# A change to a kernel

A Trainium2 kernel in raw Bass. Each change is traced through the code before it is run; then its result is given, and at the end why.

## The inputs

From the reference program:

~~~python
D_MODEL = 1024
BATCH = 1
SEQ = 512
DEPTH = 2
N_MIXERS = 2
N_SSD_LAYERS = (DEPTH + 1) // 2
N_DSA_LAYERS = DEPTH // 2
EPS = 1e-6
SSD_EXPAND = 2
SSD_D_INNER = SSD_EXPAND * D_MODEL
SSD_HEAD_DIM = 64
SSD_HEADS = SSD_D_INNER // SSD_HEAD_DIM
SSD_GROUPS = 8
SSD_HEADS_PER_GROUP = SSD_HEADS // SSD_GROUPS
SSD_STATE = 128
SSD_CONV = 4
SSD_CHUNK = 128
SSD_GN = SSD_GROUPS * SSD_STATE
SSD_CONV_DIM = SSD_D_INNER + 2 * SSD_GN
SSD_PROJ = SSD_D_INNER + SSD_CONV_DIM + SSD_HEADS
ATT_HEADS = 16
ATT_KV_HEADS = 4
ATT_Q_PER_KV = ATT_HEADS // ATT_KV_HEADS
ATT_HEAD_DIM = 64
IDX_HEADS = 8
IDX_HEAD_DIM = 64
TOPK_MAX = 256
Q_BLOCK = 128
DSA_Q_END = ATT_HEADS * ATT_HEAD_DIM
DSA_K_END = DSA_Q_END + ATT_KV_HEADS * ATT_HEAD_DIM
DSA_V_END = DSA_K_END + ATT_KV_HEADS * ATT_HEAD_DIM
DSA_QI_END = DSA_V_END + IDX_HEADS * IDX_HEAD_DIM
DSA_KI_END = DSA_QI_END + IDX_HEAD_DIM
DSA_PROJ = DSA_KI_END + IDX_HEADS
MOE_GROUPS = 4
MOE_EXPERTS_PER_GROUP = 4
MOE_TOPK = 2
~~~

The reference program's inputs, by name, type and shape:

~~~text
x: float32 [1, 512, 1024]
c: float32 [1, 1024]
ada_w: float32 [2, 1024, 6144]
ada_b: float32 [2, 6144]
norm_mix: float32 [2, 1024]
norm_ffn: float32 [2, 1024]
ssd_w_in: float32 [1, 1024, 6176]
ssd_conv_w: float32 [1, 4, 4096]
ssd_conv_b: float32 [1, 4096]
ssd_dt_bias: float32 [1, 32]
ssd_a_log: float32 [1, 32]
ssd_d: float32 [1, 32]
ssd_norm: float32 [1, 2048]
ssd_w_out: float32 [1, 2048, 1024]
dsa_w_in: float32 [1, 1024, 2120]
dsa_q_norm: float32 [1, 64]
dsa_k_norm: float32 [1, 64]
dsa_w_out: float32 [1, 1024, 1024]
moe_w_group: float32 [2, 1024, 4]
moe_b_group: float32 [2, 4]
moe_w_expert: float32 [2, 1024, 16]
moe_b_expert: float32 [2, 16]
moe_w1: float32 [2, 16, 1024, 256]
moe_w3: float32 [2, 16, 1024, 256]
moe_w2: float32 [2, 16, 256, 1024]
~~~

## The kernel

This version passes the check below. Parts that the changes do not touch are left out, as marked.

~~~python
from contextlib import ExitStack
import numpy as np
import concourse.bass as bass
from concourse import mybir
F32 = mybir.dt.float32
I32 = mybir.dt.int32
ALU = mybir.AluOpType
ACT = mybir.ActivationFunctionType
AX = mybir.AxisListType
P = 128
D = 1024
SEQ = 512
NT = SEQ // P
KD = D // P
# ... lines 15 to 17 left out
DI = 2048
G = 8
HEADS = 32
HD = 64
NS = 128
GC = DI // G
JH = HEADS // G
OFF_Z, OFF_X, OFF_B, OFF_C, OFF_DT = 0, DI, 2 * DI, 2 * DI + G * NS, 2 * DI + 2 * G * NS
CT = DI // P
CONV_TILES = (DI + 2 * G * NS) // P
GW = 2 * GC + 2 * NS
# ... lines 29 to 40 left out
OVER = 2 * SEQ // (HALF + 1)
NB = NP + OVER
OVER_AT = tuple(range(HALF, SEQ, P))
ADA_SLOT = KD * D
EXPERT_SLOT = KD * 2 * FH + 2 * D
PER_USE = {
    "n_sq": NT, "n_rs": 1, "n_xn": NT, "n_col": 1, "n_tr": KD, "n_ev0": KD // 2, "n_ev1": KD // 2,
# ... lines 48 to 51 left out
}
BY_LAYER = ("pe_t", "t_ev0", "t_ev1", "pe_h", "a_mt", "d_hid", "pe_ht", "a_ht", "pe_o", "d_yo",
            *(f"y_stored_{i}" for i in range(2)), *(f"exp13_{s}" for s in range(6)), *(f"exp2_{s}" for s in range(6)))
# ... lines 55 to 61 stand in the diff
}
CREDIT = ("pe_df", "pe_st", "pe_yt", "d_bt", "a_ex", "a_yn", "a_ye", "d_skip", "d_cb", "d_w", "d_y", "d_st", "d_mu",
          "d_ad", "p_y")
def build(nc, t):
    with ExitStack() as ctx:
# ... lines 67 to 69 left out
        def sem(name):
            if name.split(".")[0] not in BY_LAYER:
                name = name.split(".")[0]
            name = SECOND_LIFE.get(name, (name, 0))[0]
            if name not in sems:
                sems[name] = ctx.enter_context(nc.semaphore(name.replace(".", "_l")))
            return sems[name]
        def count(name, value):
            base, _, use = name.partition(".")
            if use and base in BY_LAYER:
                value = value + SECOND_LIFE.get(name, (name, 0))[1]
            elif use:
                value = value + (int(use) - (base == "x_up")) * PER_USE[base]
            return value + (base in CREDIT)
# ... lines 84 to 93 left out
            return (2 * (NP % 3) + ob) % 6
        def over_freed(ob):
            return NP - 3 + ob // 2 + 1 if ob < 6 else NP + ob - 6 + 1
# ... lines 97 to 102 stand in the diff
        bank = [ctx.enter_context(nc.psum_tensor(f"bank{i}", [P, 512], F32)) for i in range(8)]
        xn_dram = [nc.dram_tensor(f"xn_rows{l}", (SEQ, D), F32, kind="Internal").ap() for l in range(2)]
        y_dram = nc.dram_tensor("slot_rows", (NB * P, D), F32, kind="Internal").ap()
        x = sb("x_res", [P, NT, D])
        xn = sb("xn", [P, NT, D])
        wts = sb("wts", [P, 4 * EXPERT_SLOT])
        ident = sb("ident", [P, P])
        upto = sb("upto", [P, P])
        after = sb("after", [P, P])
        before = sb("before", [P, P])
        causal = sb("causal", [P, P])
        ones = sb("ones", [P, P])
        fold = sb("fold", [P, 32])
# ... lines 116 to 122 left out
        cond = sb("cond", [P, KD])
        modcol = sb("modcol", [P, 12, KD])
        adab = sb("adab", [P, 12, KD])
        normw = sb("normw", [P, 4, KD])
        acol = sb("acol", [P, 4, KD])
# ... lines 128 to 132 left out
        class Carve:
            def __init__(self):
                self.at = 0
            def __call__(self, *shape, dt=F32):
                n = int(np.prod(shape))
                v = work[:, self.at:self.at + n]
                self.at += n
                assert self.at <= 18944, self.at
# ... lines 141 to 147 left out
        xn_flat = xn[:].rearrange("p t d -> p (t d)")
# ... lines 149 to 151 left out
        hT = hT_flat.rearrange("p (k t) -> p k t", k=KD)
        cv = Carve()
        yT = cv(CT, SEQ)
        zs = [cv(NT, GC) for _ in range(2)]
        upad_at = cv.at
        upad = [cv(516) for _ in range(2)]
        cacc = [cv(SEQ) for _ in range(2)]
        th = [cv(SEQ) for _ in range(2)]
        xdt, skip, xd, yb, yn, zt, state = (cv(GC) for _ in range(7))
        decay, wmat = cv(JH, P), cv(JH, P)
        btok, cbm = cv(P), cv(P)
        tria = [cv(JH, P) for _ in range(2)]
        dtw = xd.rearrange("p (k h) -> p k h", h=HEADS)
        s1, s2 = (v.rearrange("p (t h) -> p t h", h=HEADS) for v in (btok, cbm))
        dt, aa, acs, ea, dte, s3 = (cv(NT, HEADS) for _ in range(6))
# ... lines 167 to 172 stand in the diff
        gn_w = [cv(2) for _ in range(2)]
        yss, yrs = cv(1), cv(1)
        gatebc0 = zs[0].rearrange("p a b -> p (a b)")
        xbcT = [xn_flat[:, i * 2048:(i + 1) * 2048].rearrange("p (a b) -> p a b", b=SEQ) for i in range(2)]
        mv = Carve()
        xg = [mv(D) for _ in range(2)]
# ... lines 179 to 181 left out
        yo = [mv(D) for _ in range(2)]
        yg = [[slot[4][:, (2 * i + c) * D:(2 * i + c + 1) * D] for c in range(2)] for i in range(2)] + [
            xg, [v.rearrange("p k t -> p (k t)") for v in xgT]]
        gatebc = mv(D)
# ... lines 186 to 206 left out
        low_w2 = work[:, 18944 - EXPERT_SLOT - 2 * D:18944 - EXPERT_SLOT]
        assert mv.at <= 18944 - EXPERT_SLOT - 2 * D, mv.at
# ... lines 209 to 230 left out
        gatebc1 = av(D)
# ... lines 232 to 236 left out
        down_parts.insert(4, low_w2)
        w13 = [s.rearrange("p (w k f) -> p w k f", w=2, k=KD) for s in up_parts]
        w2s = [s.rearrange("p (k n) -> p k n", k=2) for s in down_parts]
# ... lines 240 to 245 stand in the diff
        wqi = wts[:, 4096:8192].rearrange("p (k f) -> p k f", k=KD)
        wo_dsa = ada_buf.rearrange("p (c n) -> p c n", c=KD)
        w_in = t["ssd_w_in"][0].rearrange("(p k) n -> p k n", k=KD)
        ada_d = t["ada_w"].rearrange("l (p k) (j n) -> l j p k n", k=KD, j=6)
        dsa_in = t["dsa_w_in"][0].rearrange("(p k) n -> p k n", k=KD)
        def bc(ap, n):
            return ap.unsqueeze(2).broadcast_to([ap.shape[0], ap.shape[1], n])
        def rep(ap, n):
            return ap.unsqueeze(1).broadcast_to([ap.shape[0], n, ap.shape[1]])
        def row_bc(ap, n):
            return ap.rearrange("(o n) -> o n", o=1).broadcast_to([P, n])
# ... lines 257 to 263 left out
        def _(sp):
            def load_ada(i, buf, s):
                sp.dma_start(buf, ada_d[i // 6, i % 6]).then_inc(s, 16)
            def load_group(g, par):
                s = sem(f"group_w{par}")
                for dst, col, n in ((0, OFF_X, GC), (GC, OFF_B, NS), (GC + NS, OFF_C, NS), (GC + 2 * NS, OFF_Z, GC)):
                    sp.dma_start(gw[par][:, :, dst:dst + n], w_in[:, :, bass.DynSlice(g * n + col, n)]).then_inc(s, 16)
            sp.dma_start(x[:], t["x"][0].rearrange("(t p) d -> p t d", p=P)).then_inc(sem("x_in"), 16)
            for n in range(2):
                for q in range(4):
                    sp.dma_start(ada[n][:, 2 * q:2 * q + 2], ada_d[0, n][:, 2 * q:2 * q + 2]).then_inc(sem(f"ada_first{n}{q}"), 16)
            load_group(0, 0)
            load_group(1, 1)
            sp.wait_ge(sem("pe_ada"), 1)
            load_ada(2, ada[0], sem("ada_in"))
            def ssd_loads(g, par, last):
# ... lines 280 to 282 left out
                sp.wait_ge(sem("pe_ad"), g + 1)
                load_ada(g + 3, ada[0], sem("ada_in"))
# ... lines 285 to 287 left out
            def load_expert(l, e, s):
                for i, w in enumerate(("moe_w1", "moe_w3")):
                    src = t[w][l].rearrange("e (p k) f -> e p k f", k=KD)[bass.DynSlice(e, 1)].rearrange("o p k f -> (o p) k f")
                    sp.dma_start(w13[s][:, i], src).then_inc(sem(f"exp13_{s}.{l}"), 16)
            def load_w2(l, e, s):
                src = t["moe_w2"][l].rearrange("e (p k) n -> e p k n", k=2)[bass.DynSlice(e, 1)].rearrange("o p k n -> (o p) k n")
                sp.dma_start(w2s[s], src).then_inc(sem(f"exp2_{s}.{l}"), 16)
            for g in range(G):
# ... lines 296 to 303 left out
                if g == 0:
                    for n in range(0, OVER * P, SEQ):
                        rows = min(SEQ, OVER * P - n)
                        sp.dma_start(y_dram[NP * P + n:NP * P + n + rows, :], t["x"][0, 0:rows, :]).then_inc(sem("rows_set"), 16)
# ... lines 308 to 310 left out
            load_ada(11, ada[0], sem("ada_in"))
# ... lines 312 to 318 left out
            def moe_loads(l):
# ... lines 320 to 323 left out
                sp.wait_ge(sem(f"n_tr.{1 + 2 * l}"), count(f"n_tr.{1 + 2 * l}", KD))
# ... lines 325 to 374 left out
        def _(pool):
# ... lines 376 to 398 left out
            def norm(i):
                pool.wait_ge(sem(f"n_sq.{i}"), count(f"n_sq.{i}", NT))
                pool.tensor_scalar(rstd[:, i], ssq[:, i], 1.0 / D, EPS, ALU.mult, ALU.add)
                pool.drain()
                pool.tensor_tensor(rstd[:, i], rstd[:, i], expo[:, 0:NT], ALU.pow).then_inc(sem(f"n_rs.{i}"), 1)
# ... lines 404 to 419 left out
            def step(g, j, par, last):
# ... lines 421 to 426 left out
                if j < NT - 1:
# ... lines 428 to 430 left out
                    pool.tensor_tensor(xd.rearrange("p (h d) -> p h d", d=HD), xdt.rearrange("p (h d) -> p h d", d=HD),
                                       bc(dte[:, j, bass.DynSlice(g * JH, JH)], HD), ALU.mult).then_inc(sem("p_xd"), 1)
# ... lines 433 to 436 left out
                pool.tensor_tensor(yb, yb, zs[par][:, j], ALU.mult).then_inc(sem("p_y"), 1)
# ... lines 438 to 455 left out
            def moe(l):
                norm(1 + 2 * l)
# ... lines 458 to 460 left out
                def gather(b):
                    if due(2 * (b - 1)):
                        pool.wait_ge(sem(f"pe_t.{l}"), count(f"pe_t.{l}", 2 * (b - 1)))
                    pool.indirect_dma_start(xg[b % 2], None, xn_dram[l],
                                            bass.IndirectOffsetOnAxis(ap=idx[:, b:b + 1], axis=0)).then_inc(sem(f"gath{l}_{b % 2}"), 16)
# ... lines 466 to 479 left out
                for tt in range(NT):
                    for c in range(2):
                        pool.indirect_dma_start(yg[tt][c], None, y_dram,
                                                bass.IndirectOffsetOnAxis(ap=sloti[:, c, tt:tt + 1], axis=0)
# ... lines 484 to 486 left out
            norm(2)
# ... lines 488 to 493 left out
        @block.tensor
        def _(pe):
# ... lines 496 to 513 stand in the diff
            def gate(i, banks):
                for k in range(KD):
                    last = pe.matmul(bank[banks[k // 4]][:, (k % 4) * P:(k % 4 + 1) * P],
                                     modcol[:, 3 * i + 2, k:k + 1].broadcast_to([P, P]), ident[:], start=True, stop=True)
                    if k % 4 == 3:
                        last.then_inc(sem(f"pe_gate.{i}"), 1)
            def narrow(parts_bank, w):
                for k in range(KD):
                    cols = slice(32 * (k % 4), 32 * (k % 4) + 32)
                    last = pe.matmul(parts_bank[cols, :], w[:, k, :], hT[:, k, :], start=(k < 4), stop=(k >= 4))
                last.then_inc(sem("pe_parts"), 1)
            def narrow_sum(n, out, parts, cols):
                pe.wait_ge(sem("a_parts"), n)
                width = cols.stop - cols.start
                for tt in range(NT):
                    last = pe.matmul(out[:, tt * width:(tt + 1) * width], parts[:, tt * P:(tt + 1) * P], fold[:, cols],
# ... lines 530 to 545 stand in the diff
            def project_x(gn, par, j):
                n = gn * NT + j
                if due(n - 1):
                    pe.wait_ge(sem("a_xe"), n - 1)
                for k in range(KD):
                    last = mm(bank[j % 2][:], gw[par][:, k, j * P:(j + 1) * P], hT[:, k, :], k, KD)
                last.then_inc(sem("pe_x"), 1)
            def project_z(gn, par, j):
# ... lines 554 to 556 left out
                for k in range(KD):
                    last = mm(bank[2][:, 0:GC], hT[:, k, j * P:(j + 1) * P],
                              gw[par][:, k, 2 * GC:], k, KD)
                last.then_inc(sem("pe_z"), 1)
            def scan_in(g, par, j):
# ... lines 562 to 566 left out
                cols = slice(j * P, (j + 1) * P)
# ... lines 568 to 571 left out
                for i in range(3 if j < NT - 1 else 2):
                    last = pe.transpose(bank[3][:, i * P:(i + 1) * P], xbcT[par][:, i, cols], ident[:])
# ... lines 574 to 586 left out
            def scan_out(g, par, j):
# ... lines 588 to 590 left out
                if j > 0:
                    if due(g * (NT - 1) + j):
                        pe.wait_ge(sem("d_st"), count("d_st", g * (NT - 1) + j))
                    pe.matmul(bank[6][:, GC:2 * GC], xbcT[par][:, 3, j * P:(j + 1) * P], state, start=True, stop=True)
# ... lines 595 to 599 left out
                if j < NT - 1:
# ... lines 601 to 604 left out
                    pe.matmul(bank[7][:, 0:GC], btok, xd, start=True, stop=True).then_inc(sem("pe_st"), 1)
            def turn_y(g, j):
# ... lines 607 to 609 left out
                for i in range(2):
                    last = pe.transpose(bank[4][:, i * P:(i + 1) * P], yn[:, i * P:(i + 1) * P], ident[:])
# ... lines 612 to 619 left out
            pe.matmul(bank[4][:, P:2 * P], ones[:], aa.rearrange("p c h -> p (c h)"), start=True, stop=True
# ... lines 621 to 626 left out
            def group(g, par, last, even):
                for j in range(NT):
# ... lines 629 to 635 left out
                    if j > 0:
                        turn_y(g, j - 1)
                    scan_out(g, par, j)
# ... lines 639 to 645 stand in the diff
                group(i * 2, 0, False, i)
                group(i * 2 + 1, 1, False, i)
            group(G - 2, 0, False, G // 2 - 1)
# ... lines 649 to 652 left out
            def project(c, tt):
                for hh in range(2):
                    last = mm(bank[2 * tt + hh][:], yT[:, c, tt * P:(tt + 1) * P],
                              wo_ssd[(c // 2) % 2][:, c % 2, hh * 512:(hh + 1) * 512], c, CT)
                return last
            for n in range(CT // 2 - 2):
# ... lines 659 to 665 left out
            for tt in range(NT):
                for c in range(CT - 4, CT):
                    last = project(c, tt)
                last.then_inc(sem("pe_wo"), 1)
            def moe(l):
                i = 1 + 2 * l
                gate(i, (2, 3))
                norm(i)
# ... lines 674 to 676 left out
                narrow_sum(2 + 2 * l, bank[4], rt_parts, slice(0, NG + NE)).then_inc(sem(f"pe_rt.{l}"), 1)
# ... lines 678 to 680 left out
                pe.matmul(bank[5][:, NT * NE:2 * NT * NE], ones[:], m2, start=True, stop=True).then_inc(sem(f"pe_rank.{l}"), 1)
                pe.wait_ge(sem(f"d_r.{l}"), count(f"d_r.{l}", 1))
                for n in range(8):
                    last = mm(bank[6][:, 0:NB], R[:, n, :], Bm[:, n, :], n, 8)
                last.then_inc(sem(f"pe_idx.{l}"), 1)
                def turn_rows(b):
                    par = b % 2
                    pe.wait_ge(sem(f"gath{l}_{par}"), 16 * (b // 2) + 16)
                    for hh in range(2):
                        if due(b):
                            pe.wait_ge(sem(f"t_ev{hh}.{l}"), count(f"t_ev{hh}.{l}", b))
                        for k in range(4):
                            kk_ = hh * 4 + k
                            last = pe.transpose(bank[hh][:, k * P:(k + 1) * P], xg[par][:, kk_:D:KD], ident[:])
# ... lines 695 to 729 left out
                def down_pair(b):
# ... lines 731 to 734 left out
                    for hh in range(2):
                        for k in range(2):
                            for side in range(2):
                                half = slice(side * HALF, (side + 1) * HALF)
                                last = mm(bank[6 + hh][half, :], hidT[:, k, half],
                                          w2s[s + side][:, k, hh * 512:(hh + 1) * 512], k, 2)
                    last.then_inc(sem(f"pe_o.{l}"), 1)
                def down_over(ob):
# ... lines 743 to 745 left out
                    for hh in range(2):
                        for k in range(2):
                            last = mm(bank[6 + hh][:], hidT[:, k, :], w2s[s][:, k, hh * 512:(hh + 1) * 512], k, 2)
# ... lines 749 to 767 left out
                for first_ob in range(0, OVER, 5):
                    with filled(pe, filling, first_ob):
                        for ob in range(first_ob, first_ob + 5):
                            with filled(pe, filling, ob):
# ... lines 772 to 775 left out
                                if ob < OVER - 2:
                                    with filled(pe, filling, ob + 2):
                                        turn_rows(NP + ob + 2)
# ... lines 779 to 786 stand in the diff
            hT_ready(2)
            pe.wait_ge(sem("wqi_in"), 16 * 8)
            pe.wait_ge(sem("d_gate.2"), count("d_gate.2", 2))
            narrow(bank[3], wiw)
            for j in range(5):
                if due(j - 1):
                    pe.wait_ge(sem("a_qi"), j - 1)
                for k in range(KD):
                    lw = wqi[:, k, j * P:(j + 1) * P] if j < 4 else kiw[:, k, :]
                    last = mm(bank[j % 2][:], lw, hT[:, k, :], k, KD)
                last.then_inc(sem("pe_qi"), 1)
                if j == 1:
                    narrow_sum(3, bank[2], wi_parts, slice(32 - IH, 32)).then_inc(sem("pe_wi"), 1)
            pe.wait_ge(sem("a_qi"), 5)
            def index(tt):
# ... lines 802 to 804 left out
                for h in range(IH):
# ... lines 806 to 808 left out
                    rows = slice((h % 2) * HD, (h % 2 + 1) * HD)
                    pe.matmul(bank[6 + n % 2][:, 0:w], qiT[rows, h // 2, tt * P:(tt + 1) * P], kiT[rows, 0:w],
# ... lines 811 to 815 left out
            def turn_qk(tt):
                pe.wait_ge(sem("d_qkn"), tt + 1)
                pe.wait_ge(sem("a_rel"), IH * min(tt + 2, NT - 1))
                for gi in range(3):
# ... lines 820 to 822 left out
                    for i in range(4):
                        src = qkn[:, (gi * 4 + i) * P:(gi * 4 + i + 1) * P]
                        last = pe.transpose(bank[6 + n % 2][:, i * P:(i + 1) * P], src, ident[:])
                    last.then_inc(sem("pe_qk"), 1)
            for tt in range(NT):
# ... lines 828 to 832 left out
                for i in range(3):
                    for k in range(KD):
                        last = mm(bank[b0 + i][:], hT[:, k, tt * P:(tt + 1) * P], (wq[0], wq[1], wkv)[i][:, k, :], k, KD)
# ... lines 836 to 844 left out
            def scores(u):
                tt, kv = u // 4, u % 4
                w = (tt + 1) * P
                for i in range(4):
                    h = 4 * kv + i
                    rows = slice((h % 2) * HD, (h % 2 + 1) * HD)
# ... lines 851 to 865 left out
            def spread_rinv(u):
# ... lines 867 to 871 left out
                for i in range(4):
                    for s in range(2):
                        h = (2 * a + s) * 4 + i
                        last = pe.matmul(bank[4 + n % 2][s * HD:(s + 1) * HD, i * P:(i + 1) * P],
                                         rinv[:, h:h + 1].broadcast_to([P, HD]), ident[:], start=True, stop=True)
                last.then_inc(sem("pe_pt"), 1)
            def attend(u):
# ... lines 879 to 882 left out
                for c in range(tt + 1):
                    for s in range(2):
                        kv = 2 * a + s
                        last = mm(bank[6][s * HD:(s + 1) * HD, :], V[:, c, kv * HD:(kv + 1) * HD], PT[s][:, c, :], c, tt + 1)
                last.then_inc(sem("pe_pv"), 1)
            def project_out(tt, q):
# ... lines 889 to 894 left out
                for k in range(4 * (q % 2), 4 * (q % 2) + 4):
                    last = mm(xo_bank(tt, hh)[:], oT[tt % 2][:, k, :], wo_dsa[:, k, hh * 512:(hh + 1) * 512], k, KD)
# ... lines 897 to 915 left out
        def _(act):
# ... lines 917 to 919 left out
            def squares(i):
                for tt in range(NT):
                    if i > 0:
                        act.wait_ge(sem("x_up"), (i - 1) * NT + tt + 1)
                    act.activation(xn[:, tt], x[:, tt], ACT.Square, accum_out=ssq[:, i, tt:tt + 1]).then_inc(sem(f"n_sq.{i}"), 1)
            def norm(i):
# ... lines 926 to 949 stand in the diff
            norm(0)
            parts_out(1, dt_parts, bank[5])
# ... lines 952 to 954 left out
            def conv_in(gn, par, j):
# ... lines 956 to 962 left out
                act.activation(cacc[j % 2], bank[j % 2][:], ACT.Identity, bias=gp[par][:, j, 4:5],
# ... lines 964 to 968 left out
            def z_tanh(gn, j):
# ... lines 970 to 973 left out
                act.activation(zt, bank[2][:, 0:GC], ACT.Tanh, scale=0.5).then_inc(sem("a_zt"), 1)
# ... lines 975 to 989 left out
            def group(g, par, last):
                for j in range(NT):
# ... lines 992 to 1003 left out
                    act.activation(yn, yb, ACT.Square, scale=0.5 * GC ** -0.5, accum_out=yss).then_inc(sem("a_sq"), 1)
# ... lines 1005 to 1021 left out
            def moe(l):
# ... lines 1023 to 1032 left out
                act.wait_ge(sem(f"n_xn.{i}"), count(f"n_xn.{i}", NT))
                act.dma_start(xn_dram[l].rearrange("(t p) d -> p t d", p=P), xn[:]).then_inc(sem(f"xn_stored.{l}"), 16)
# ... lines 1035 to 1040 left out
                def turned(b):
# ... lines 1042 to 1045 left out
                    for k in range(4):
                        act.activation(xgT[par][:, 4 + k, :], bank[1][:, k * P:(k + 1) * P], ACT.Identity,
                                       bias=modcol[:, 3 * i, 4 + k:5 + k], scale=acol[:, i, 4 + k:5 + k])
# ... lines 1049 to 1133 left out
            def exponents(u):
# ... lines 1135 to 1137 left out
                for i in range(4):
                    act.activation(Sm[u % 2][:, i, 0:w], Sm[u % 2][:, i, 0:w], ACT.Exp, bias=nmx[:, kv, i:i + 1],
# ... lines 1140 to 1163 left out
        def _(dve):
# ... lines 1165 to 1168 left out
            def ts_(out, a, s1_, s2_, op0, op1=ALU.bypass):
                if s2_ is None:
                    dve.tensor_scalar(out, a, s1_, None, op0)
                else:
                    dve.tensor_scalar(out, a, s1_, s2_, op0, op1)
                dve.drain()
            def stt(out, a, s, b, op0, op1):
                return dve.scalar_tensor_tensor(out=out, in0=a, scalar=s, in1=b, op0=op0, op1=op1)
            def red(out, a, op):
                dve.tensor_reduce(out, a, AX.X, op)
                dve.drain()
            def ada_sum(buf, chunks, out=None):
                for k in chunks:
                    if k == 0:
                        ins = dve.tensor_scalar(buf[:, 0], buf[:, 0], cond[:, 0:1], None, ALU.mult)
                    else:
                        ins = stt(out if k == KD - 1 and out is not None else buf[:, 0], buf[:, k], cond[:, k:k + 1],
                                  buf[:, 0], ALU.mult, ALU.add)
# ... lines 1187 to 1194 stand in the diff
                    dve.tensor_scalar(xn[:, tt], x[:, tt], rstd[:, i, tt:tt + 1], None, ALU.mult).then_inc(sem(f"n_xn.{i}"), 1)
                if i == 0:
                    first_pieces()
                dve.drain()
                stt(acol[:, i], modcol[:, 3 * i + 1], 1.0, normw[:, i], ALU.add, ALU.mult).then_inc(sem(f"n_col.{i}"), 1)
# ... lines 1200 to 1206 stand in the diff
                    dve.wait_ge(sem(f"pe_gate.{i}"), count(f"pe_gate.{i}", hh + 1))
# ... lines 1208 to 1232 stand in the diff
            ts_(s3, s1, -1.0, None, ALU.mult)
            dve.tensor_tensor(s2, s1, s3, ALU.min).then_inc(sem("d_v"), 1)
            ts_(s1, s1, 0.0, None, ALU.max)
            dve.wait_ge(sem("a_dt"), 1)
            ts_(s3, s2, 2.0, None, ALU.add)
# ... lines 1238 to 1241 left out
            ts_(dt, s3, 1.0 / (2 * LOG1P_TERMS + 1), 1.0 / (2 * LOG1P_TERMS - 1), ALU.mult, ALU.add)
            for n in range(LOG1P_TERMS - 2, -1, -1):
                tt_(dt, dt, s3, ALU.mult)
                ts_(dt, dt, 1.0 / (2 * n + 1), None, ALU.add)
# ... lines 1246 to 1250 left out
            a2 = bank[4][:, 0:P].rearrange("p (c h) -> p c h", h=HEADS)
            last2 = bank[4][:, P:2 * P].rearrange("p (c h) -> p c h", h=HEADS)
# ... lines 1253 to 1259 left out
            def conv(gn, par, j):
                n = gn * NT + j
                dve.wait_ge(sem("a_xe"), n + 1)
                for k in range(3):
                    ins = stt(cacc[j % 2], upad[j % 2][:, k:k + SEQ], gp[par][:, j, k:k + 1], cacc[j % 2], ALU.mult, ALU.add)
                    if k < 2:
                        dve.drain()
                ins.then_inc(sem("d_cv"), 1)
# ... lines 1268 to 1271 left out
            def z_silu(gn, par, j):
                n = gn * NT + j
                dve.wait_ge(sem("a_zt"), n + 1)
                stt(zs[par][:, j], zt, 1.0, bank[2][:, 0:GC], ALU.add, ALU.mult).then_inc(sem("d_zs"), 1)
# ... lines 1276 to 1281 left out
            def group(g, par, last):
                hs = bass.DynSlice(g * JH, JH)
                for j in range(NT):
                    m = g * NT + j
                    dve.wait_ge(sem("pe_xt"), m + 1)
                    dve.tensor_tensor(heads(xdt), heads(bank[3][:, 0:GC]), bc(dt[:, j, hs], HD), ALU.mult).then_inc(sem("d_xdt"), 1)
                    if due(m):
                        dve.wait_ge(sem("p_y"), count("p_y", m))
                    dve.tensor_tensor(heads(skip), heads(bank[3][:, 0:GC]), bc(dsk[:, hs], HD), ALU.mult).then_inc(sem("d_skip"), 1)
# ... lines 1291 to 1302 left out
                    if j == 0:
                        dve.tensor_copy(yb, bank[6][:, 0:GC]).then_inc(sem("d_y"), 1)
                    else:
                        dve.tensor_tensor(heads(yb), heads(bank[6][:, GC:2 * GC]), bc(ea[:, j, hs], HD), ALU.mult)
                        dve.drain()
                        dve.tensor_tensor(yb, yb, bank[6][:, 0:GC], ALU.add).then_inc(sem("d_y"), 1)
                    if j == 0:
                        dve.wait_ge(sem("pe_st"), count("pe_st", g * (NT - 1) + j + 1))
                        dve.tensor_copy(state, bank[7][:, 0:GC]).then_inc(sem("d_st"), 1)
                    elif j < NT - 1:
                        dve.tensor_tensor(heads(state), heads(state), bc(s3[:, j, hs], HD), ALU.mult)
                        dve.drain()
                        dve.wait_ge(sem("pe_st"), count("pe_st", g * (NT - 1) + j + 1))
                        dve.tensor_tensor(state, state, bank[7][:, 0:GC], ALU.add).then_inc(sem("d_st"), 1)
# ... lines 1317 to 1322 left out
                    if j == 0:
                        dve.wait_ge(sem("ada_in"), g * 16 + 16)
                        ada_sum(ada[0], range(0, 3))
                    if j == 1:
                        ada_sum(ada[0], range(3, 6))
# ... lines 1328 to 1334 stand in the diff
                group(i * 2 + 1, 1, False)
            group(G - 2, 0, False)
            group(G - 1, 1, True)
            dve.wait_ge(sem("p_y"), count("p_y", G * NT))
            for n in range(2):
                dve.wait_ge(sem("ada_in"), 16 * (G + 1 + n))
                ada_sum(ada[0], range(KD), late_sum[n]).then_inc(sem("d_late"), 1)
            for tt in range(NT):
                dve.wait_ge(sem("pe_wo"), CT // 2 - 2 + tt + 1)
                for hh in range(2):
                    half = slice(hh * 512, (hh + 1) * 512)
                    dve.tensor_tensor(xn[:, tt, half], bank[2 * tt + hh][:], gatebc0[:, half], ALU.mult)
                dve.drain()
                dve.tensor_tensor(x[:, tt], x[:, tt], xn[:, tt], ALU.add).then_inc(sem("x_up.1"), 1)
            def onehot(dst, vals, mx):
                red(mx, vals, ALU.max)
                tt_(cand, vals, bc(mx, 4), ALU.is_equal)
                tt_(cand, cand, pref[:], ALU.mult)
                red(g3, cand, ALU.max)
                tt_(dst, cand, bc(g3, 4), ALU.is_equal)
            def moe(l):
# ... lines 1356 to 1363 stand in the diff
                dve.wait_ge(sem(f"rt_in.{l}"), count(f"rt_in.{l}", 80))
                tt_(lg, bank[4][:, 0:80].rearrange("p (t e) -> p t e", e=20), rep(rtb, NT), ALU.add)
                onehot(goh, lg[:, :, 0:NG], mx1)
                dve.tensor_tensor(gsh, lg[:, :, 0:NG], bc(mx1, 4), ALU.subtract).then_inc(sem(f"d_g.{l}"), 1)
                by_group = [P, NT, NG, EG]
                group = goh.unsqueeze(3).broadcast_to(by_group)
# ... lines 1370 to 1377 left out
                for c, oh in ((0, oh1), (1, oh2)):
                    dve.tensor_tensor(M[:, c].rearrange("p t (g e) -> p t g e", e=EG),
                                      oh.unsqueeze(2).broadcast_to(by_group), group, ALU.mult)
# ... lines 1381 to 1383 left out
                dve.tensor_tensor(picked[1], M, row64[:].unsqueeze(1).unsqueeze(1).broadcast_to([P, 2, NT, NE]), ALU.mult)
# ... lines 1385 to 1392 left out
                ts_(over, tot, float(OVER_AT[0]), None, ALU.is_gt)
                for at in OVER_AT[1:]:
                    stt(over, tot, float(at), over, ALU.is_gt, ALU.add)
                    dve.drain()
                dve.tensor_tensor_scan(cumi, ones[:, 0:NE], over, 0.0, ALU.mult, ALU.add)
# ... lines 1398 to 1404 left out
                tt_(picked[0], M, rank.unsqueeze(1).broadcast_to([P, 2, NT, NE]), ALU.mult)
# ... lines 1406 to 1528 left out
            for tt in range(NT):
                b0 = 3 * (tt % 2)
                dve.wait_ge(sem("a_sqs"), tt + 1)
                dve.tensor_reduce(hss, sqs.rearrange("p (h d) -> p h d", d=HD), AX.X, ALU.add).then_inc(sem("d_hss"), 1)
# ... lines 1533 to 1567 left out
            def output(tt, hh):
# ... lines 1569 to 1572 left out
                ins = dve.tensor_tensor(x[:, tt, half], x[:, tt, half], xo[hh], ALU.add)
                if hh == 1:
                    ins.then_inc(sem("x_up.3"), 1)
# ... lines 1576 to 1606 left out
~~~

## The check

Each version is built for the chip and then run in the instruction-level simulator with its race detector on. The run must end, and the outputs must be finite and agree with the reference within bounds. A version can fail by a data race, a semaphore race, a deadlock, NaN or inf, wrong values, a read of memory that it has not written, or a refusal by the build. The simulator fills memory that was never written with NaN and refuses most reads of bytes that still belong to an earlier tile. The race detector takes semaphore waits and drains, with what follows from them, as order. Queue order serves between TensorE's matmuls and transposes, except in the row-tile case below; on another engine it does not order a compute instruction's write after an earlier compute instruction's read, whatever the distance. It also counts as data races, when nothing orders them, two engines on one PSUM bank and 32-partition quadrant, reads included; two matmuls from different row tiles of one tiling mode into one bank and quadrant; and two Pool instructions in which different Q7 cores both read or both write the same 16 partitions, the cores being counted from each operand's start partition. A wait on an engine's compute instruction covers its earlier compute instructions. Most reads of SBUF or PSUM bytes last written under another tensor's name are refused, padding included.

## Change 1, to the kernel above

~~~diff
--- before.py
+++ after.py
@@ -55,7 +55,7 @@
 SECOND_LIFE = {
     **{f"exp13_{s}.1": (f"ada_first0{s}", 16) for s in range(4)}, "exp13_4.1": ("ada_first10", 16), "exp13_5.1": ("ada_first11", 16),
     "exp2_0.1": ("group_w0", 16 * G * 2), "exp2_1.1": ("group_w1", 16 * G * 2), "exp2_2.1": ("wo_in0", 64), "exp2_3.1": ("wo_in1", 64),
-    "exp2_4.1": ("ada_first12", 16), "exp2_5.1": ("ada_first13", 16), "y_stored_0.1": ("c_in", 16), "y_stored_1.1": ("par_in", 160),
+    "exp2_4.1": ("ada_first12", 16), "exp2_5.1": ("ada_first13", 16), "y_stored_0.1": ("c_in", 64), "y_stored_1.1": ("par_in", 112),
     "pe_t.1": ("pe_x", G * NT), "t_ev0.1": ("d_cv", G * NT), "t_ev1.1": ("a_xe", G * NT), "pe_h.1": ("pe_y", G * NT),
     "a_mt.1": ("a_th", G * NT), "d_hid.1": ("d_zs", G * NT), "pe_ht.1": ("pe_xt", G * NT), "a_ht.1": ("a_zt", G * NT),
     "pe_o.1": ("pe_cb", G * NT), "d_yo.1": ("d_xdt", G * NT),
@@ -97,6 +97,8 @@
         def over_use(ob):
             s = over_slot(ob)
             return sum(1 for p in range(NP) if p % 3 == s // 2) + sum(1 for o in range(ob) if over_slot(o) == s)
+        def norm_bank(i, k):
+            return bank[k % 2] if i > 0 else bank[k % 6]
         def credit(eng, names):
             for name in names:
                 eng.sem_inc(sem(name), 1)
@@ -167,6 +169,7 @@
         dtb, alog, dsk = cv(HEADS), cv(HEADS), cv(HEADS)
         dt_parts = cacc[1]
         prow, brow = th[0][:, 0:P], th[1][:, 0:P]
+        ada_col = cv(KD)
         cwT = cv(5, CONV_TILES)
         nwT = cv(CT)
         gp = [cv(4, 5) for _ in range(2)]
@@ -240,6 +243,8 @@
         gw = [s.rearrange("p (k f) -> p k f", k=KD) for s in slot[0:2]]
         wo_ssd = [hT_flat[:, i * 2048:(i + 1) * 2048].rearrange("p (c n) -> p c n", c=2) for i in range(2)]
         ada = [ada_buf.rearrange("p (k n) -> p k n", k=KD), yT.rearrange("p c t -> p (c t)").rearrange("p (k n) -> p k n", k=KD)]
+        small_rows = zs[1].rearrange("p a b -> p (a b)")[0:16, :]
+        ada_pick = cv(GC)
         late_sum = [zs[1].rearrange("p a b -> p (a b)"), work[:, upad_at:upad_at + D]]
         wq = [ada_buf[:, i * 4096:(i + 1) * 4096].rearrange("p (k f) -> p k f", k=KD) for i in range(2)]
         wkv = wts[:, 0:4096].rearrange("p (k f) -> p k f", k=KD)
@@ -496,18 +501,32 @@
             credit(pe, [n for n in CREDIT if n[:2] == "pe"])
             def mm(out, lhsT, rhs, k, n):
                 return pe.matmul(out, lhsT, rhs, start=(k == 0), stop=(k == n - 1))
-            def ada_columns(rows, at=0):
+            def ada_total(rows, at):
+                for q in range(4):
+                    quarter = slice(32 * q, 32 * q + 32)
+                    last = pe.matmul(bank[7][quarter, at:at + GC], ones[:, 0:32], rows[:, q * GC:(q + 1) * GC], start=True, stop=True)
+                return last
+            def ada_product(n, buf):
                 for k in range(KD):
-                    last = pe.matmul(bank[7][:, GC + at + k:GC + at + k + 1], rows[:, k:D:KD], ones[:, 0:1], start=True, stop=True)
-                return last
+                    if k % 2 == 0:
+                        pe.wait_ge(sem(f"ada_first{n}{k // 2}"), 16)
+                    for q in range(4):
+                        quarter = slice(32 * q, 32 * q + 32)
+                        last = mm(bank[7][quarter, n * GC:(n + 1) * GC], cond[:, k:k + 1].broadcast_to([P, 32]),
+                                  buf[:, k, q * GC:(q + 1) * GC], k, KD)
+                last.then_inc(sem("pe_ada"), 1)
+            def turn_x(i, chunks):
+                for k in chunks:
+                    if i > 0 and k >= 2:
+                        pe.wait_ge(sem(f"n_ev{k % 2}.{i}"), count(f"n_ev{k % 2}.{i}", k // 2))
+                    if i == 0 and k >= 6:
+                        pe.wait_ge(sem(f"n_ev{k % 2}.{i}"), 1)
+                    for tt in range(NT):
+                        last = pe.transpose(norm_bank(i, k)[:, tt * P:(tt + 1) * P], xn[:, tt, k:D:KD], ident[:])
+                    last.then_inc(sem(f"n_tr.{i}"), 1)
             def norm(i):
                 pe.wait_ge(sem(f"n_xn.{i}"), count(f"n_xn.{i}", NT))
-                for k in range(KD):
-                    if k >= 2:
-                        pe.wait_ge(sem(f"n_ev{k % 2}.{i}"), count(f"n_ev{k % 2}.{i}", k // 2))
-                    for tt in range(NT):
-                        last = pe.transpose(bank[k % 2][:, tt * P:(tt + 1) * P], xn[:, tt, k:D:KD], ident[:])
-                    last.then_inc(sem(f"n_tr.{i}"), 1)
+                turn_x(i, range(KD))
             def hT_ready(i):
                 pe.wait_ge(sem(f"n_ev0.{i}"), count(f"n_ev0.{i}", KD // 2))
                 pe.wait_ge(sem(f"n_ev1.{i}"), count(f"n_ev1.{i}", KD // 2))
@@ -530,16 +549,21 @@
                                      start=True, stop=True)
                 return last
             pe.wait_ge(sem("consts"), 1)
-            pe.wait_ge(sem("par_in"), 160)
-            pe.transpose(bank[2][:, 0:P], prow, ident[:])
-            pe.transpose(bank[2][:, P:P + CONV_TILES + CT], brow[0:CONV_TILES + CT, :],
+            pe.wait_ge(sem("c_in"), 64)
+            for k in range(KD):
+                last = pe.transpose(bank[6][:, 16 * k:16 * k + 16], small_rows[:, k:D:KD], ident[0:16, 0:16])
+            last.then_inc(sem("pe_par"), 1)
+            pe.wait_ge(sem("a_c"), 1)
+            pe.wait_ge(sem("d_cond"), 1)
+            ada_product(0, ada[0])
+            pe.wait_ge(sem("n_xn.0"), NT)
+            turn_x(0, range(6))
+            ada_product(1, ada[1])
+            turn_x(0, (6, 7))
+            pe.wait_ge(sem("par_in"), 112)
+            pe.transpose(bank[6][:, P:2 * P], prow, ident[:])
+            pe.transpose(bank[6][:, 2 * P:2 * P + CONV_TILES + CT], brow[0:CONV_TILES + CT, :],
                          ident[0:CONV_TILES + CT, 0:CONV_TILES + CT]).then_inc(sem("pe_par"), 1)
-            pe.wait_ge(sem("d_first"), 1)
-            ada_columns(ada[0][:, 0]).then_inc(sem("pe_ada"), 1)
-            pe.wait_ge(sem("d_first"), 2)
-            pe.wait_ge(sem("d_ada"), 1)
-            ada_columns(ada[1][:, 0]).then_inc(sem("pe_ada"), 1)
-            norm(0)
             hT_ready(0)
             narrow(bank[5], dtw)
             narrow_sum(1, bank[3], dt_parts, slice(0, HEADS)).then_inc(sem("pe_dt"), 1)
@@ -639,7 +663,7 @@
                     if not last:
                         project_z(g + 1, 1 - par, j)
                 pe.wait_ge(sem("d_ps"), g + 1)
-                ada_columns(ada[0][:, 0]).then_inc(sem("pe_ad"), 1)
+                ada_total(ada[0][:, 0], GC).then_inc(sem("pe_ad"), 1)
                 turn_y(g, NT - 1)
             pe.wait_ge(sem("d_ada"), 2)
             with pe.Fori(0, G // 2 - 1) as i:
@@ -779,8 +803,8 @@
                                 down_over(ob)
             pe.wait_ge(sem("x_up.1"), count("x_up.1", NT))
             pe.wait_ge(sem("d_late"), 2)
-            ada_columns(late_sum[0])
-            ada_columns(late_sum[1], KD).then_inc(sem("pe_ada"), 1)
+            ada_total(late_sum[0], 0)
+            ada_total(late_sum[1], GC).then_inc(sem("pe_ada"), 1)
             moe(0)
             gate(2, (2, 3))
             norm(2)
@@ -926,24 +950,24 @@
                 act.wait_ge(sem(f"n_col.{i}"), count(f"n_col.{i}", 1))
                 for k in range(1, KD, 2):
                     act.wait_ge(sem(f"n_tr.{i}"), count(f"n_tr.{i}", k + 1))
-                    act.activation(hT[:, k, :], bank[1][:], ACT.Identity, bias=modcol[:, 3 * i, k:k + 1],
+                    act.activation(hT[:, k, :], norm_bank(i, k)[:], ACT.Identity, bias=modcol[:, 3 * i, k:k + 1],
                                    scale=acol[:, i, k:k + 1]).then_inc(sem(f"n_ev1.{i}"), 1)
             def parts_out(n, parts, parts_bank):
                 act.wait_ge(sem("pe_parts"), n)
                 copy(parts, parts_bank[:]).then_inc(sem("a_parts"), 1)
             act.dma_start(ccol[:], t["c"][0].rearrange("(p k) -> p k", k=KD)).then_inc(sem("c_in"), 16)
+            act.dma_start(small_rows[0:12, :], t["ada_b"].rearrange("l (j n) -> (l j) n", j=6)).then_inc(sem("c_in"), 16)
+            act.dma_start(small_rows[12:16:2, :], t["norm_mix"]).then_inc(sem("c_in"), 16)
+            act.dma_start(small_rows[13:16:2, :], t["norm_ffn"]).then_inc(sem("c_in"), 16)
             s = sem("par_in")
-            act.dma_start(dtw, w_in[:, :, OFF_DT:OFF_DT + HEADS]).then_inc(s, 16)
-            act.dma_start(adab[:], t["ada_b"].rearrange("l (j p k) -> p (l j) k", j=6, k=KD)).then_inc(s, 16)
-            act.dma_start(normw[:, 0:4:2], t["norm_mix"].rearrange("l (p k) -> p l k", k=KD)).then_inc(s, 16)
-            act.dma_start(normw[:, 1:4:2], t["norm_ffn"].rearrange("l (p k) -> p l k", k=KD)).then_inc(s, 16)
+            act.dma_start(prow, t["ssd_conv_w"][0].rearrange("a (c p) -> (a c) p", p=P)).then_inc(s, 16)
+            act.dma_start(brow[0:CONV_TILES, :], t["ssd_conv_b"][0].rearrange("(c p) -> c p", p=P)).then_inc(s, 16)
+            act.dma_start(brow[CONV_TILES:CONV_TILES + CT, :], t["ssd_norm"][0].rearrange("(c p) -> c p", p=P)).then_inc(s, 16)
             act.dma_start(dtb, row_bc(t["ssd_dt_bias"][0], HEADS)).then_inc(s, 16)
             act.dma_start(alog, row_bc(t["ssd_a_log"][0], HEADS)).then_inc(s, 16)
             act.dma_start(dsk, row_bc(t["ssd_d"][0], HEADS)).then_inc(s, 16)
-            act.dma_start(prow, t["ssd_conv_w"][0].rearrange("a (c p) -> (a c) p", p=P)).then_inc(s, 16)
-            act.dma_start(brow[0:CONV_TILES, :], t["ssd_conv_b"][0].rearrange("(c p) -> c p", p=P)).then_inc(s, 16)
-            act.dma_start(brow[CONV_TILES:CONV_TILES + CT, :], t["ssd_norm"][0].rearrange("(c p) -> c p", p=P)).then_inc(s, 16)
-            act.wait_ge(sem("c_in"), 16)
+            act.dma_start(dtw, w_in[:, :, OFF_DT:OFF_DT + HEADS]).then_inc(s, 16)
+            act.wait_ge(sem("c_in"), 64)
             act.activation(cond[:], ccol[:], ACT.Tanh, scale=0.5).then_inc(sem("a_c"), 1)
             act.wait_ge(sem("x_in"), 16)
             squares(0)
@@ -1187,8 +1211,13 @@
                     if k < KD - 1:
                         dve.drain()
                 return ins
-            def ada_out(i, at=0):
-                return dve.tensor_tensor(modcol[:, i, :], bank[7][:, GC + at:GC + at + KD], adab[:, i, :], ALU.add)
+            def ada_out(i, at, pick, col):
+                dve.tensor_tensor(pick.rearrange("p (r k) -> p r k", k=KD), bank[7][:, at:at + GC].rearrange("p (r k) -> p r k", k=KD),
+                                  bc(fold[:], KD), ALU.mult)
+                dve.drain()
+                dve.tensor_reduce(col, pick.rearrange("p (r k) -> p k r", k=KD), AX.X, ALU.add)
+                dve.drain()
+                return dve.tensor_tensor(modcol[:, i, :], col, adab[:, i, :], ALU.add)
             def norm(i):
                 dve.wait_ge(sem(f"n_rs.{i}"), count(f"n_rs.{i}", 1))
                 for tt in range(NT):
@@ -1200,7 +1229,7 @@
                 dve.drain()
                 for k in range(0, KD, 2):
                     dve.wait_ge(sem(f"n_tr.{i}"), count(f"n_tr.{i}", k + 1))
-                    dve.tensor_scalar(hT[:, k, :], bank[0][:], acol[:, i, k:k + 1], modcol[:, 3 * i, k:k + 1],
+                    dve.tensor_scalar(hT[:, k, :], norm_bank(i, k)[:], acol[:, i, k:k + 1], modcol[:, 3 * i, k:k + 1],
                                       ALU.mult, ALU.add).then_inc(sem(f"n_ev0.{i}"), 1)
             def gate(i, banks, dst):
                 for hh in range(2):
@@ -1208,25 +1237,25 @@
                     dve.tensor_copy(dst.rearrange("p (q k) -> p k q", k=KD)[:, 4 * hh:4 * hh + 4, :],
                                     bank[banks[hh]][:].rearrange("p (k q) -> p k q", k=4)).then_inc(sem(f"d_gate.{i}"), 1)
             def first_pieces():
-                for n in range(2):
-                    for q in range(4):
-                        dve.wait_ge(sem(f"ada_first{n}{q}"), 16)
-                        ins = ada_sum(ada[n], range(2 * q, 2 * q + 2))
-                    ins.then_inc(sem("d_first"), 1)
-                dve.wait_ge(sem("par_in"), 160)
+                dve.wait_ge(sem("pe_par"), 1)
+                rows = bank[6][:, 0:P].rearrange("p (k i) -> p i k", i=16)
+                dve.tensor_copy(adab[:], rows[:, 0:12, :])
+                dve.tensor_copy(normw[:], rows[:, 12:16, :])
+                dve.drain()
                 for n in range(2):
                     dve.wait_ge(sem("pe_ada"), n + 1)
-                    ada_out(n).then_inc(sem("d_ada"), 1)
+                    ada_out(n, n * GC, ada_pick, ada_col).then_inc(sem("d_ada"), 1)
             dve.wait_ge(sem("consts"), 1)
             red(fold[:], ident[:].rearrange("p (g e) -> p e g", e=32), ALU.add)
             dve.wait_ge(sem("a_c"), 1)
             stt(cond[:], cond[:], 1.0, ccol[:], ALU.add, ALU.mult)
             dve.drain()
-            ts_(cond[:], cond[:], 0.5, None, ALU.mult)
+            dve.tensor_scalar(cond[:], cond[:], 0.5, None, ALU.mult).then_inc(sem("d_cond"), 1)
+            dve.drain()
             norm(0)
-            dve.wait_ge(sem("pe_par"), 1)
-            dve.tensor_scalar(cwT.rearrange("p a c -> p (a c)"), bank[2][:, 0:160], 0.5, None, ALU.mult)
-            dve.tensor_scalar(nwT, bank[2][:, 160:160 + CT], 0.5, None, ALU.mult)
+            dve.wait_ge(sem("pe_par"), 2)
+            dve.tensor_scalar(cwT.rearrange("p a c -> p (a c)"), bank[6][:, P:P + 160], 0.5, None, ALU.mult)
+            dve.tensor_scalar(nwT, bank[6][:, P + 160:P + 160 + CT], 0.5, None, ALU.mult)
             dve.drain().then_inc(sem("d_par"), 1)
             dve.wait_ge(sem("pe_dt"), 1)
             tt_(s1, bank[3][:, 0:P].rearrange("p (c h) -> p c h", h=HEADS), rep(dtb, NT), ALU.add)
@@ -1328,7 +1357,12 @@
                     if j == 2:
                         ada_sum(ada[0], range(6, KD)).then_inc(sem("d_ps"), 1)
                 dve.wait_ge(sem("pe_ad"), g + 1)
-                dve.tensor_tensor(modcol[:, bass.DynSlice(g + 2, 1), :], bank[7][:, GC:GC + KD].unsqueeze(1),
+                dve.tensor_tensor(ada_pick.rearrange("p (r k) -> p r k", k=KD), bank[7][:, GC:2 * GC].rearrange("p (r k) -> p r k", k=KD),
+                                  bc(fold[:], KD), ALU.mult)
+                dve.drain()
+                dve.tensor_reduce(ada_col, ada_pick.rearrange("p (r k) -> p k r", k=KD), AX.X, ALU.add)
+                dve.drain()
+                dve.tensor_tensor(modcol[:, bass.DynSlice(g + 2, 1), :], ada_col.unsqueeze(1),
                                   adab[:, bass.DynSlice(g + 2, 1), :], ALU.add).then_inc(sem("d_ad"), 1)
             with dve.Fori(0, G // 2 - 1) as i:
                 group(i * 2, 0, False)
@@ -1356,8 +1390,8 @@
                 i = 1 + 2 * l
                 if l == 0:
                     dve.wait_ge(sem("pe_ada"), 3)
-                    ada_out(10)
-                    ada_out(11, KD)
+                    ada_out(10, 0, gatebc[:, 0:GC], gatebc[:, GC:GC + KD])
+                    ada_out(11, GC, gatebc[:, 0:GC], gatebc[:, GC:GC + KD])
                 gate(i, (2, 3), gatebc)
                 norm(i)
                 dve.wait_ge(sem(f"pe_rt.{l}"), count(f"pe_rt.{l}", 1))
~~~

### Trace

1. The hunks in order.
 - SECOND_LIFE: second-life bases become `c_in` 64 and `par_in` 112.
 - `norm_bank`: norm 0 uses banks 0 to 5, later norms banks 0 and 1.
 - New buffers: `ada_col` (8 words), `ada_pick` (256 words), and `small_rows`, a view of `zs[1]` on partitions 0 to 15.
 - PE helpers: `ada_total` and `ada_product` write bank 7 by quadrant, columns 0:256 or 256:512; `turn_x` replaces the transpose loop.
 - PE prologue: small rows to bank 6, product 0, six transposes, product 1, two transposes, then prow and brow to bank 6.
 - PE `group` and the lines before `moe(0)`: `ada_total` replaces `ada_columns`.
 - ACT: `norm_bank`, and new parameter DMAs on `c_in` and `par_in`.
 - DVE: `ada_out` with pick and column scratch, `norm_bank`, `first_pieces`, `d_cond`, parameters read from bank 6, the group's pick, and `gatebc` as scratch in `moe`.

2. Semaphore totals. `c_in` gets ccol, ada_b, norm_mix and norm_ffn: 4 × 16 = 64, matching both waits for 64 and the new base. `par_in` gets prow, two brow parts, dtb, alog, dsk and dtw: 7 × 16 = 112, matching PE's wait and the base. DVE no longer waits on `par_in`; it reads dtb only after `pe_dt`, which PE raises after its own wait for 112. These close.

3. Space in `cv`, in words: yT 8192, zs 2048, upad 1032, cacc 1024, th 1024, seven of 256 make 1792, decay and wmat 1024, btok and cbm 256, tria 1024, six of 128 make 768, three of 32 make 96, ada_col 8, cwT 160, nwT 16, gp 40, gn_w 4, yss and yrs 2, ada_pick 256. The sum is 18766, or 75064 bytes, under 18944 words (75776 bytes). The assert holds.

4. Small rows. Eight transposes put `small_rows[:, k:D:KD]`, a [16, 128] operand, into bank 6 columns 16k to 16k+15. Out[p, i] is row i at 8p + k. DVE's view `(k i) -> p i k` gives adab[p, i, k] from rows 0 to 11 and normw from rows 12 to 15. Norm_mix lands in rows 12 and 14, hence normw 0 and 2; norm_ffn in 13 and 15. That agrees with the old layout. The step-2 partitions are on DMA destinations in dim 0, not on a compute operand. PE waits `c_in` 64 first, so the bytes are written.

5. Values of `ada_product`. Stationary `cond[:, k:k+1]` broadcast to 32 columns gives 32 equal rows per quadrant q, columns 256q to 256q+255. The first trip k = 0 starts each quadrant, k = 7 stops it. The four open groups lie in different quadrants, which the Trainium skill's PSUM page calls independent. DVE multiplies by `fold`, one where p % 32 == r, and sums over r: for p = 32q + r the index is 256q + 8r + k = 8p + k. Correct. Product 1's start flags clear bits for bank 7, but product 0 is complete by then and its data stay.

6. Norm 0 banks. k = 0 to 5 take banks 0 to 5 with no wait. k = 6 returns to bank 0 and waits `n_ev0.0` >= 1; k = 7 returns to bank 1 and waits `n_ev1.0` >= 1. Could this deadlock? DVE reaches its first evacuation after `pe_ada` 2, and PE raises that in `ada_product(1, ada[1])` before `turn_x(0, (6, 7))`. No cycle.

7. Bank 6 reuse. DVE copies adab and normw out of bank 6 after `pe_par` 1. PE writes prow into bank 6 only after k = 6's wait on `n_ev0.0`, raised later by DVE and past the drain in `first_pieces`. Ordered.

8. Bank 7 between the two products. PE side: `ada_product(0, ada[0])` raises `pe_ada` to 1, then `pe.wait_ge(sem("n_xn.0"), NT)`, then `turn_x(0, range(6))`, then `ada_product(1, ada[1])`. DVE side: `first_pieces` does `dve.wait_ge(sem("pe_ada"), n + 1)`; at n = 0 it passes at 1 and `ada_out(0, 0, ...)` reads `bank[7][:, 0:GC]` on all 128 partitions. What holds PE's second product back until that read is over?
 - The four `n_xn.0` increments come from the scaling loop, before `first_pieces` is called, so they say nothing about the read.
 - `turn_x(0, range(6))` has no wait: with i = 0, only k >= 6 waits.
 - `ada_product(1)` waits only on `ada_first10` to `ada_first13`, raised by SP's DMAs. SP issues these before any wait on DVE.
 - The removed lines held `pe.wait_ge(sem("d_ada"), 1)` before the second `ada_columns`; the remaining `d_ada` wait, for 2, comes after product 1.
 Nothing orders DVE's read of columns 0:256 with PE's writes of columns 256:512, in the same bank and all four quadrants. Disjoint columns do not help: the Trainium skill's PSUM page says a different address in the same bank and quadrant still collides, and the check counts the pair as a data race. All deciding lines are printed, so this fault follows.

9. Group loop. `ada_total(ada[0][:, 0], GC)` comes after `d_ps`, and DVE's state reads of bank 7 at j = 0 to 2 precede the `ada_sum` that raises it. DVE's pick read follows `pe_ad`. The next group's waits at bank 7 are partly left out; no finding is taken there.

10. `moe(0)`. `ada_out(11, GC, gatebc[:, 0:GC], gatebc[:, GC:GC + KD])` ends with a tensor_tensor reading gatebc columns 256 to 263, with no drain. `gate(i, (2, 3), gatebc)` then waits `pe_gate.1`, raised by PE from modcol 5 and ident, not from this read, and writes gatebc columns including 256 to 259. Queue order on DVE does not order a write after an earlier read. This is a second data race of the same class, met much later. Between `ada_out(10)` and `ada_out(11)` the column is rewritten only after a drain, so that pair closes.

11. Weighing. Counts, space, layout and the wait cycle close. Step 8 gives an unordered PE write and DVE read in bank 7 in the prologue, present on every schedule as a missing order; step 10 gives a later one. The build has no printed reason to refuse. The forecast is a data race, first met at bank 7 between `ada_product(1)` and `ada_out(0)`.

Verdict before the run: it fails with a data race (chance of passing: 3 in 100).

### Result

The version failed with a data race.

~~~text
PsumBankConflict: PSUM bank conflict (core 0): PE WRITE(bank7) and the earlier DVE READ(bank7) both use PSUM bank 7, partitions 0-31, and nothing orders them: the earlier instruction is DVE instruction #10 and engine PE is only synchronized with DVE instructions through #7.
Prior Instruction I-8423 : DVE TensorTensor wait:S[pe_ada]>=1 out=[dt.float32@work_set+18510:[[18944, 128], [1, 256]]] in=[dt.float32@bank7_set:[[512, 128], [1, 256]], dt.float32@fold_set:[[32, 128], [1, 32], [0, 8]]] op=AluOpType.mult 
Current Instruction I-2150 :  PE Matmult wait:S[ada_first10]>=16 out=[dt.float32@bank7_set+256:[[512, 32], [1, 256]]] in=[dt.float32@work_set:[[18944, 128], [1, 256]], dt.float32@cond_set:[[8, 128], [0, 32]]] start_tensor_calc=True stop_tensor_calc=False tile_size=(128, 32) tile_position=(0, 0) 
~~~

## Trying a fix

Step 8 found this: DVE #10 is the `pe_ada` >= 1 read of bank 7 in `ada_out(0)`, and the PE write at column 256 is `ada_product(1)`. A repair must part them; waiting for both products on DVE adds no PE wait. Step 10's missing drain is mended too.

~~~diff
--- before.py
+++ after.py
@@ -1244,5 +1244,5 @@
                 dve.drain()
                 for n in range(2):
-                    dve.wait_ge(sem("pe_ada"), n + 1)
+                    dve.wait_ge(sem("pe_ada"), 2)
                     ada_out(n, n * GC, ada_pick, ada_col).then_inc(sem("d_ada"), 1)
             dve.wait_ge(sem("consts"), 1)
@@ -1393,4 +1393,5 @@
                     ada_out(10, 0, gatebc[:, 0:GC], gatebc[:, GC:GC + KD])
                     ada_out(11, GC, gatebc[:, 0:GC], gatebc[:, GC:GC + KD])
+                    dve.drain()
                 gate(i, (2, 3), gatebc)
                 norm(i)
~~~

With `pe_ada` at 2 both products are complete before DVE reads bank 7, and PE's next write there follows its wait for `d_ada` 2. PE reaches the second increment without an evacuation, so no cycle arises. The added drain closes the `gatebc` read before `gate` writes. No count or space changes. The remaining risk is a hidden fault in left-out lines, such as the bank 7 waits in `scan_out` or readers of the parameters. Chance of passing: 82 in 100.

The patched version passed the check.

The pass confirms that waiting for both products orders bank 7; the patched version was not run on a chip. It cures the fault: the first pick's read of bank 7 can no longer overlap the second product. The missing order between the two in one bank was itself the fault. A PE wait for `d_ada` 1 before `ada_product(1, ada[1])` would serve instead, with DVE's wait left at `n + 1`. Together with DVE's wait for 2 it would deadlock, because each engine would wait for the other. The added drain was not tested alone. "PE's next write there follows its wait for `d_ada` 2" is partly a guess, since lines 612 to 626 are partly left out.

## Why change 1 failed

The deciding rule is the check's: two engines on one PSUM bank and 32-partition quadrant need an order, whatever columns they touch. The Trainium skill's PSUM page agrees. Before the change, `pe.wait_ge(sem("d_ada"), 1)` held the second `ada_columns` back until the first read was over. A chip is exposed too: by that page an overlap raises `PSUM_COLLISION` and the read mostly returns wrong data. Whether the two overlap in time there was not tested.

The trace in hindsight. The forecast before the failing run was right, and step 8, which decided it, holds. Step 3's total stands: the message's `work_set+18510` is where `ada_pick` begins, and 18510 + 256 = 18766. Step 10's second race is supported by the printed code, but the failing run stopped earlier, and the patched version already has a `dve.drain()` after `ada_out(11, ...)`, so no run shows that race. Step 9 stopped at left-out lines and made no claim there.

To carry over. When two results share one PSUM bank and a change removes the producer's wait for the consumer, check that every read of the first result is ordered against the writes of the second, by bank and quadrant, even where the columns are disjoint.
